# A change to a kernel

A Trainium2 kernel in Tile. Each change is traced through the code before it is run; then its result is given, and at the end why.

## The inputs

From the reference program:

~~~python
D_MODEL = 2048
BATCH = 1
SEQ = 512
DEPTH = 1
DEC_BATCH = 8
DEC_SEQ = 1
PAST_LEN = 4096
PAGE_SIZE = 128
D_A = D_MODEL // 2
HEAD = 64
H_A = D_A // HEAD
LORA_W = 64
LORA_A = 64
D_B = D_MODEL // 2
CONV_K = 31
PLE_DIM = 256
SHIFT_W = 3 * D_A + LORA_W + LORA_A
N_IN = SHIFT_W + D_A + 2 * D_B + D_B + 2 * D_MODEL
RMS_EPS = 1e-6
LN_EPS = 1e-5
GN_EPS = 64e-5
kernel_name = 'rwkv7_conformer_gated_hybrid_step'
_first_inputs = setup_inputs
_narrow_inputs = setup_inputs
~~~

The reference program's inputs, by name, type and shape:

~~~text
x_prompt: float32 [1, 512, 2048]
x_sample: float32 [8, 1, 2048]
state_shift: float32 [1, 8, 3200]
state_wkv: float32 [1, 8, 16, 64, 64]
state_conv: float32 [1, 8, 30, 1024]
p_prompt: float32 [1, 1, 512, 256]
p_sample: float32 [1, 8, 1, 256]
norm_g: float32 [1, 2048]
w_in: float32 [1, 2048, 11392]
shift_mu: float32 [1, 3200]
w0: float32 [1, 1024]
w_lora_b: float32 [1, 64, 1024]
a0: float32 [1, 1024]
a_lora_b: float32 [1, 64, 1024]
k_k: float32 [1, 1024]
k_a: float32 [1, 1024]
r_k: float32 [1, 16, 64]
lnx_g: float32 [1, 1024]
lnx_b: float32 [1, 1024]
w_proj_a: float32 [1, 1024, 2048]
conv_w: float32 [1, 31, 1024]
conv_b: float32 [1, 1024]
cln_g: float32 [1, 1024]
cln_b: float32 [1, 1024]
w_proj_b: float32 [1, 1024, 2048]
w_out: float32 [1, 2048, 2048]
w_ple: float32 [1, 256, 2048]
w_ple_gate: float32 [1, 2048, 2048]
final_g: float32 [2048]
~~~

## The kernel

This version passes the check below.

~~~python
import math
from contextlib import ExitStack
import numpy as np
import concourse.bass as bass
import concourse.tile as tile
from concourse import mybir
F32 = mybir.dt.float32
F32R = mybir.dt.float32r
AF = mybir.ActivationFunctionType
ALU = mybir.AluOpType
AX = mybir.AxisListType
PSUM = bass.MemoryType.PSUM
DRAM = bass.MemoryType.DRAM
P = 128
T = 520
NPR = 512
NS = 8
HF = T // 2
KD = 16
NCH = 8
CDEC = math.exp(-0.5)
RMS_EPS = 1e-6
LN_EPS = 1e-5
GN_EPS = 64e-5
O_MU, O_W0, O_A0, O_KK, O_KA, O_RK, O_LG, O_LB = 0, 25, 33, 41, 49, 57, 65, 73
O_CW, O_CB, O_CG, O_CBB, O_NG, O_FG, N_PRM = 81, 329, 337, 345, 353, 369, 385
C_ID, C_CEN, C_BD, C_ONE, C_GM, C_RM, C_TT, N_CST = 0, 128, 256, 384, 512, 640, 1152, 1408
M_R, M_K, M_V, M_L, M_GA, M_GLA, M_GLB, M_GB, M_SA, M_SB = 0, 8, 16, 24, 25, 33, 41, 49, 57, 73
TILES = [M_L]
for _p in range(8):
    TILES += [M_K + _p, M_R + _p, M_V + _p, M_GA + _p, M_GLB + _p, M_GLA + _p, M_GB + _p]
    TILES += [M_SA + 2 * _p + _i for _i in range(2)]
TILES += [M_SA + _i for _i in range(16, 32)]
def body(nc, tc, a):
    with ExitStack() as es:
        es.enter_context(tc.manual_schedule(engines={mybir.EngineType.PE}))
        pool = lambda name, **k: es.enter_context(tc.tile_pool(name=name, **k))
        cp = pool("cp", bufs=1)
        wp = pool("wp", bufs=3)
        xp = pool("xp", bufs=2 * KD)
        pm = pool("pm", bufs=2, space=PSUM)
        pa = pool("pa", bufs=4, space=PSUM)
        dr = pool("dr", bufs=1, space=DRAM)
        def dtile(name, shape):
            return dr.tile(shape, F32, name=name, tag=name)
        sga_d = dtile("sga_d", [KD, P, T])
        sgb_d = dtile("sgb_d", [KD, P, T])
        oa_d = dtile("oa_d", [8, P, T])
        c_d = dtile("c_d", [8, P, T])
        gb_d = dtile("gb_d", [8, P, T])
        sv_d = dtile("sv_d", [6, NS, 1024])
        os_d = dtile("os_d", [NS, 1024])
        dma = nc.sync.dma_start
        vec, act, gps = nc.vector, nc.scalar.activation, nc.gpsimd
        def tt(eng, out, x, y, op):
            eng.tensor_tensor(out, x, y, op=op)
        def split(x, hi, lo):
            act(hi, x, AF.Copy)
            tt(vec, lo, x, hi.bitcast(F32), ALU.subtract)
        seq = []
        for m in TILES:
            seq += [a["win"][m][:, 0:8], a["win"][m][:, 8:16]]
        for j in range(KD):
            seq += [a["wpa"][j], a["wpb"][j]]
        for j in range(KD):
            seq += [a["wout"][j][:, 0:8], a["wout"][j][:, 8:16]]
        for j in range(KD):
            seq += [a["wpg"][j][:, 0:8], a["wpg"][j][:, 8:16], a["wpl"][j]]
        loaded, ready = [], []
        def load():
            n = len(loaded)
            if n < len(seq):
                kc = seq[n].shape[1]
                w = wp.tile([P, 8, P], F32, name="w", bufs=2)
                dma(out=w[:, :kc], in_=seq[n])
                loaded.append(w[:, :kc])
        def prepare():
            n = len(ready)
            w = loaded[n]
            kc = w.shape[1]
            wh = wp.tile([P, 8, P], F32R, name="wh", bufs=3)
            wl = wp.tile([P, 8, P], F32R, name="wl", bufs=3)
            ready.append((wh, wl))
            for k in range(0, kc, 4):
                ks = slice(k, min(k + 4, kc))
                split(w[:, ks], wh[:, ks], wl[:, ks])
                yield 3
        used = [0]
        gens = []
        def start(g, first=False):
            gens.insert(0 if first else len(gens), [0, g])
        def tick():
            for e in list(gens):
                if e[0] > 0:
                    e[0] -= 1
                    continue
                try:
                    e[0] = (next(e[1]) or 1) - 1
                except StopIteration:
                    gens.remove(e)
        def gemm(nk, xs):
            o = pm.tile([P, 2, 512], F32, name="mm")
            for k in range(nk):
                if k % 8 == 0:
                    n = used[0]
                    used[0] += 1
                    while len(loaded) < min(n + 4, len(seq)):
                        load()
                    for _ in range(len(ready), min(n + 3, len(loaded))):
                        start(prepare(), True)
                    wh, wl = ready[n]
                xh, xl = xs[k]
                for i, (w, x) in enumerate(((wh, xh), (wh, xl), (wl, xh))):
                    for h in range(2):
                        nc.tensor.matmul(o[:, h, :HF], lhsT=w[:, k % 8, :], rhs=x[:, h * HF:(h + 1) * HF],
                                         start=(k == 0 and i == 0), stop=(k == nk - 1 and i == 2))
                tick()
            return o[:, :, :HF]
        def drain():
            while gens:
                tick()
        v2 = lambda ap: ap.rearrange("p (h t) -> p h t", h=2)
        prm = cp.tile([P, N_PRM], F32, name="prm")
        dma(out=prm, in_=a["prm"])
        col = lambda o, i: prm[:, o + i:o + i + 1]
        nsh = cp.tile([P, 25, 9], F32, name="nsh")
        bvs = cp.tile([P, 8, NS], F32, name="bvs")
        sls = cp.tile([P, 8, NS], F32, name="sls")
        twh = cp.tile([P, T], F32R, name="twh")
        twl = cp.tile([P, T], F32R, name="twl")
        rs = cp.tile([P, T], F32, name="rs")
        sxs = ExitStack()
        sx = sxs.enter_context(tc.tile_pool(name="sx", bufs=1))
        xn, xts = [], []
        for k in range(KD):
            x = sx.tile([P, T], F32, name="x", bufs=16)
            dma(out=x, in_=a["xT"][k])
            xh = xp.tile([P, T], F32R, name="xh", tag="x")
            xl = xp.tile([P, T], F32R, name="xl", tag="x")
            act(xh, x, AF.Copy, scale=col(O_NG, k))
            vec.scalar_tensor_tensor(xl, x, col(O_NG, k), xh.bitcast(F32), op0=ALU.mult, op1=ALU.subtract)
            xn.append((xh, xl))
            xts.append(x)
            if k in (1, 7):
                load()
                for _ in prepare():
                    pass
        cst = cp.tile([P, N_CST], F32, name="cst")
        dma(out=cst, in_=a["cst"])
        muss = cp.tile([P, 25, NS], F32, name="muss")
        dma(out=muss, in_=a["ssT"])
        ident = cst[:, C_ID:C_ID + P]
        cen = cst[:, C_CEN:C_CEN + P]
        bd = cst[:, C_BD:C_BD + P]
        ones = cst[:, C_ONE:C_ONE + P]
        gmask = cst[:, C_GM:C_GM + P]
        rmask = cst[:, C_RM:C_RM + NPR]
        ttinit = cst[:, C_TT:C_TT + 256]
        eps = cp.tile([P, 4], F32, name="eps")
        gps.memset(eps[:, 0:1], RMS_EPS)
        gps.memset(eps[:, 1:2], LN_EPS)
        gps.memset(eps[:, 2:3], GN_EPS)
        cr = cp.tile([P, 3, P], F32R, name="cr")
        bdr, cenr, oner = cr[:, 0, :], cr[:, 1, :], cr[:, 2, :]
        omu = cp.tile([P, 25], F32, name="omu")
        oka = cp.tile([P, 8], F32, name="oka")
        def aux(name="aux"):
            return pa.tile([P, 512], F32, name=name, tag="aux")
        def colsum(lhsT, hi, lo, n):
            out = []
            step = n if n <= 512 else HF
            for h in range(0, n, step):
                o = aux()
                nc.tensor.matmul(o[:, :step], lhsT=lhsT, rhs=hi[:, h:h + step], start=True, stop=False)
                nc.tensor.matmul(o[:, :step], lhsT=lhsT, rhs=lo[:, h:h + step], start=False, stop=True)
                out.append((h, step, o))
            return out
        def stats():
            acc = [None, None]
            for k in range(KD):
                j = int(k % 8 in (1, 4, 6))
                sq = sx.tile([P, T], F32, name=f"sq{j}", bufs=4 - j)
                if j:
                    tt(gps, sq, xts[k], xts[k], ALU.mult)
                else:
                    act(sq, xts[k], AF.Square)
                if acc[j] is None:
                    acc[j] = sq
                else:
                    tt(gps if j else vec, acc[j], acc[j], sq, ALU.add)
            gps.tensor_scalar(omu, prm[:, O_MU:O_MU + 25], -1.0, 1.0, op0=ALU.mult, op1=ALU.add)
            gps.tensor_scalar(oka, prm[:, O_KA:O_KA + 8], -1.0, 1.0, op0=ALU.mult, op1=ALU.add)
            tt(gps, muss, muss, prm[:, O_MU:O_MU + 25].unsqueeze(2).to_broadcast([P, 25, NS]), ALU.mult)
            for i, x in enumerate((bd, cen, ones)):
                act(cr[:, i, :], x, AF.Copy)
            yield 26
            for h in range(2):
                hs = slice(h * HF, (h + 1) * HF)
                o = aux()
                for j in range(2):
                    nc.tensor.matmul(o[:, :HF], lhsT=ones, rhs=acc[j][:, hs], start=(j == 0), stop=(j == 1))
                act(rs[:, hs], o[:, :HF], AF.Sqrt, scale=1.0 / 2048, bias=eps[:, 0:1])
                vec.reciprocal(rs[:, hs], rs[:, hs])
        start(stats())
        o_lora = gemm(16, xn)
        o_k0 = gemm(16, xn)
        sxs.close()
        kqs = ExitStack()
        kq = kqs.enter_context(tc.tile_pool(name="kq", bufs=1, side="right", reuse_waits="tile"))
        gs = ExitStack()
        gp = gs.enter_context(tc.tile_pool(name="gp", bufs=14, reuse_waits="tile"))
        kp = gs.enter_context(tc.tile_pool(name="kp", bufs=1, reuse_waits="tile"))
        def gt(name):
            return gp.tile([P, T], F32, name=name, tag="g")
        def parts(x, n=T):
            hi = gp.tile([P, T], F32R, name="hi", tag="g")[:, :n]
            lo = gp.tile([P, T], F32R, name="lo", tag="g")[:, :n]
            split(x, hi, lo)
            return hi, lo
        def et(name):
            return kp.tile([P, T], F32, name=name, tag="e", bufs=6)
        def scaled(o):
            p = et("p")
            tt(vec, v2(p), o, v2(rs), ALU.mult)
            return p
        def shifted(m, o, out):
            p = scaled(o)
            q = et("q")
            act(q[:, 1:T], p[:, 0:T - 1], AF.Copy, scale=col(O_MU, m))
            gps.tensor_copy(nsh[:, m, :], p[:, 511:520])
            gps.memset(q[:, 0:1], 0.0)
            gps.tensor_copy(q[:, NPR:T], muss[:, m, :])
            vec.scalar_tensor_tensor(out, p, omu[:, m:m + 1], q, op0=ALU.mult, op1=ALU.add)
        def silu(o, out):
            p = scaled(o)
            s = et("sg")
            act(s, p, AF.Sigmoid)
            tt(gps, out, p, s, ALU.mult)
        tw = et("tw")
        shifted(M_L, o_lora, tw)
        act(tw[0:64, :], tw[0:64, :], AF.Tanh)
        split(tw, twh, twl)
        def half(h):
            return slice(64 * h, 64 * h + 64)
        tts = kq.tile([P, NCH, 64], F32, name="tts")
        gps.memset(tts, 0.0)
        d11 = kq.tile([P, NCH, 32], F32, name="d11")
        gps.memset(d11, 0.0)
        flag = {"inv": False, "done": -1}
        def wkv(p, k, box):
            lor = kq.tile([P, P], F32, name="lor")
            dma(out=lor, in_=a["lora"][:, p * P:(p + 1) * P])
            kk = gt("kk")
            act(kk, k, AF.Copy, scale=col(O_KK, p))
            sq = gt("sq")
            act(sq, kk, AF.Square)
            sh, sl_ = parts(sq)
            yield 4
            lorh = kq.tile([P, P], F32R, name="lorh")
            lorl = kq.tile([P, P], F32R, name="lorl")
            split(lor, lorh, lorl)
            yield 2
            sg = gt("sig")
            av = gt("a")
            for j, (out, off) in enumerate(((sg, O_W0), (av, O_A0))):
                js = half(j)
                for h in range(2):
                    hs = slice(h * HF, (h + 1) * HF)
                    o = aux()
                    for i, (w, x) in enumerate(((lorh, twh), (lorh, twl), (lorl, twh))):
                        nc.tensor.matmul(o[:, :HF], lhsT=w[js, :], rhs=x[js, hs], start=(i == 0), stop=(i == 2))
                    act(out[:, hs], o[:, :HF], AF.Sigmoid, bias=col(off, p))
                yield 2
            cs = gt("cs")
            vec.tensor_tensor_scan(cs[:, :NPR], rmask, sg[:, :NPR], initial=0.0, op0=ALU.mult, op1=ALU.add)
            yield 2
            rn = sq
            for h, n, o in colsum(bdr, sh, sl_, T):
                vec.tensor_scalar(rn[:, h:h + n], o[:, :n], 1e-24, None, op0=ALU.max)
            act(rn, rn, AF.Sqrt)
            vec.reciprocal(rn, rn)
            vec.scalar_tensor_tensor(kk, kk, -1.0, rn, op0=ALU.mult, op1=ALU.mult)
            yield 4
            sp = kq.tile([P, 6, NS], F32, name="sp", bufs=2)
            ep = gt("ep").rearrange("p (c t) -> p c t", t=65)
            act(ep[:, :, 1:65], cs[:, :NPR].rearrange("p (c t) -> p c t", t=64), AF.Exp, scale=-CDEC)
            em = cs
            act(em[:, :NPR], cs[:, :NPR], AF.Exp, scale=CDEC)
            act(sp[:, 0, :], sg[:, NPR:], AF.Exp, scale=-CDEC)
            gps.memset(ep[:, :, 0:1], 1.0)
            b = gt("b")
            vec.scalar_tensor_tensor(b, kk, -1.0, av, op0=ALU.mult, op1=ALU.mult)
            kf = av
            gps.tensor_scalar(kf, av, col(O_KA, p), oka[:, p:p + 1], op0=ALU.mult, op1=ALU.add)
            tt(gps, kf, kf, k, ALU.mult)
            while "r" not in box:
                yield 1
            r = box["r"]
            yield 4
            rk = gt("rk")
            vec.scalar_tensor_tensor(rk, r, col(O_RK, p), kf, op0=ALU.mult, op1=ALU.mult)
            rh, rl = parts(rk)
            while "v" not in box or flag["done"] < p - 1:
                yield 1
            v = box["v"]
            bv = gt("bv")
            yield 3
            for h, n, o in colsum(bdr, rh, rl, T):
                tt(vec, bv[:, h:h + n], o[:, :n], v[:, h:h + n], ALU.mult)
            gps.tensor_copy(bvs[:, p, :], bv[:, NPR:])
            suv = kq.tile([P, 2, NCH, 2, 64], F32, name="suv")
            oe = aux().rearrange("p (w x) -> p w x", x=P)
            oo = aux().rearrange("p (w x) -> p w x", x=P)
            for w in range(4):
                nc.tensor.transpose(oe[:, w, :], v[:, w * P:(w + 1) * P], ident)
            for w in range(3):
                nc.tensor.transpose(oo[:, w, :], v[:, 64 + w * P:192 + w * P], ident)
            nc.tensor.transpose(oo[0:64, 3, :], v[:, 448:512], ident)
            nc.tensor.matmul(oo[64:128, 3, 0:64], lhsT=v[0:64, 0:64], rhs=ident[0:64, 0:64], start=True, stop=True)
            def put(out, x):
                n = x.shape[1]
                act(out, x.unsqueeze(2).to_broadcast([64, n, 2, 64]), AF.Copy)
            put(suv[64:128, 0, 1::2], oe[64:128, :, 0:64])
            put(suv[0:64, 1, 0::2], oe[0:64, :, 64:128])
            put(suv[64:128, 0, 2::2], oo[64:128, 0:3, 0:64])
            put(suv[64:128, 0, 0:1], oo[64:128, 3:4, 0:64])
            put(suv[0:64, 1, 1::2], oo[0:64, :, 64:128])
            gps.memset(suv[0:64, 0, 0, 0, :], 0.0)
            gps.memset(suv[64:128, 1, 0, 0, :], 0.0)
            ar = [kq.tile([P, NCH, 2, 64], F32, name=f"ar{h}") for h in range(2)]
            bk = kq.tile([P, NCH, 2, 64], F32, name="bk")
            ch = lambda x: x[:, :NPR].rearrange("p (c t) -> p c t", t=64)
            for h in range(2):
                s = half(h)
                tt(vec, ar[h][s, :, 0, :], ch(kk)[s], ep[s, :, 0:64], ALU.mult)
                tt(gps, ar[h][s, :, 1, :], ch(r)[s], ep[s, :, 1:65], ALU.mult)
                tt(vec, bk[s, :, h, :], ch(b)[s], ch(em)[s], ALU.mult)
                tt(gps, bk[s, :, 1 - h, :], ch(kf)[s], ch(em)[s], ALU.mult)
            for i, x in enumerate((kk, b, kf, r, v)):
                vec.tensor_copy(sp[:, 1 + i, :], x[:, NPR:])
            yield 9
            nb = kq.tile([P, NCH, 2, 64], F32, name="nb")
            f2 = lambda x: x.rearrange("p c a t -> p c (a t)")
            for h in range(2):
                s, u = half(h), half(1 - h)
                for c0 in (0, 4):
                    o = aux().rearrange("p (c x) -> p c x", x=P)
                    for c in range(4):
                        nc.tensor.matmul(o[:, c, :], lhsT=bk[s, c0 + c].rearrange("p a t -> p (a t)"),
                                         rhs=ar[h][s, c0 + c].rearrange("p a t -> p (a t)"), start=True, stop=True)
                    mk = lambda s: gmask[s].unsqueeze(1).to_broadcast([64, 4, P])
                    tt(vec, f2(nb[s, c0:c0 + 4]), o[s], mk(s), ALU.mult)
                    tt(vec, f2(ar[h][u, c0:c0 + 4]), o[u], mk(u), ALU.mult)
                    yield 2
            flag["inv"] = True
            nd = dr.tile([2, NCH, 2, 32, 32], F32, name="nd", tag="nd", bufs=2)
            td = dr.tile([2, NCH, 2, 32, 32], F32, name="td", tag="td", bufs=2)
            for h in range(2):
                for e in range(2):
                    dma(out=nd[h, :, e].rearrange("c s t -> s c t"),
                        in_=nb[h * 64 + e * 32:h * 64 + e * 32 + 32, :, 0, e * 32:e * 32 + 32])
            o = aux()
            nc.tensor.transpose(o[:48, :P], sp.rearrange("p a b -> p (a b)"), ident)
            st = kq.tile([48, P], F32, name="st")
            act(st, o[:48, :P], AF.Copy)
            dma(out=sv_d.rearrange("v b c -> (v b) c")[:, p * P:(p + 1) * P], in_=st)
            bh = bk.rearrange("p c a t -> p c (a t)")
            tt(gps, bh, bh, ep[:, :, 64:65].to_broadcast([P, NCH, P]), ALU.mult)
            ni = kq.tile([P, 32, 32], F32, name="ni")
            for g in range(4):
                dma(out=ni[g * 32:(g + 1) * 32], in_=nd.rearrange("h c e s t -> (h c e) s t"))
            yield 5
            gps.memset(ni.rearrange("p s t -> p (s t)")[:, 0::33], 1.0)
            ti = kq.tile([P, 8, 32], F32, name="ti")
            gps.tensor_scalar(ti.rearrange("p i t -> p (i t)"), ttinit, 1.0, 0.0, op0=ALU.mult, op1=ALU.add)
            yield 5
            bkt = kq.tile([P, NCH, P], F32, name="bkt")
            for c0 in (0, 4):
                o = aux().rearrange("p (c x) -> p c x", x=P)
                for c in range(4):
                    nc.tensor.transpose(o[:, c, :], bh[:, c0 + c, :], ident)
                act(bkt[:, c0:c0 + 4, :], o, AF.Copy)
            for t in range(1, 32):
                tm = kq.tile([P, 8, 32], F32, name="tm", bufs=2)
                tt(vec, tm[:, :, :t + 1], ti[:, :, :t + 1],
                   ni[:, 0:t + 1, t].unsqueeze(1).to_broadcast([P, 8, t + 1]), ALU.mult)
                vec.tensor_reduce(ti[:, :, t], tm[:, :, :t + 1], axis=AX.X, op=ALU.add)
                yield 1
            flag["inv"] = False
            for g in range(4):
                dma(out=td.rearrange("h c e i t -> (h c e) i t")[:, g * 8:(g + 1) * 8, :], in_=ti[g * 32:(g + 1) * 32])
            for h in range(2):
                gps.memset(tts[h * 64:h * 64 + 32, :, 32:64], 0.0)
                for e in range(2):
                    dma(out=tts[h * 64 + e * 32:h * 64 + e * 32 + 32, :, e * 32:e * 32 + 32],
                        in_=td[h, :, e].rearrange("c i t -> i c t"))
                vec.transpose(d11[h * 64:h * 64 + 32], tts[h * 64:h * 64 + 32, :, 0:32])
            yield 15
            o = aux().rearrange("p (c x) -> p c x", x=64)
            for c in range(NCH):
                for h in range(2):
                    s = half(h)
                    nc.tensor.matmul(o[s, c, 0:32], lhsT=nb[s, c, 0, :], rhs=d11[s, c, :], start=True, stop=True)
            yt = kq.tile([P, NCH, 32], F32, name="yt")
            act(yt, o[:, :, 0:32], AF.Copy)
            yield 3
            o = aux().rearrange("p (c x) -> p c x", x=64)
            for c in range(NCH):
                for h in range(2):
                    s = half(h)
                    nc.tensor.matmul(o[h * 64:h * 64 + 32, c, 0:32], lhsT=yt[s, c, :], rhs=tts[s, c, 32:64], start=True, stop=True)
            for h in range(2):
                vec.tensor_copy(tts[h * 64:h * 64 + 32, :, 32:64], o[h * 64:h * 64 + 32, :, 0:32])
            oc = aux("oc").rearrange("p (c x) -> p c x", x=64)
            sf = kq.tile([P, 64], F32, name="sf")
            for c in range(NCH):
                x = aux().rearrange("p (c x) -> p c x", x=64)
                for h in range(2):
                    nc.tensor.matmul(x[half(h), 0, :], lhsT=ar[h][:, c, 0, :], rhs=suv[:, h, c, 0, :], start=True, stop=True)
                for h in range(2):
                    nc.tensor.matmul(oc[half(h), c, :], lhsT=suv[:, h, c, 0, :], rhs=ar[h][:, c, 1, :], start=True, stop=False)
                xs = kq.tile([P, 64], F32, name="xs", bufs=2)
                vec.tensor_copy(xs, x[:, 0, :])
                yield 2
                for h in range(2):
                    s = half(h)
                    nc.tensor.matmul(x[s, 1, :], lhsT=tts[s, c, :], rhs=xs[s, :], start=True, stop=True)
                vec.tensor_copy(suv[0:64, 0, c, 1, :], x[0:64, 1, :])
                act(suv[64:128, 1, c, 1, :], x[64:128, 1, :], AF.Copy)
                yield 2
                for h in range(2):
                    nc.tensor.matmul(x[half(h), 2, :], lhsT=bkt[:, c, h * 64:h * 64 + 64], rhs=suv[:, h, c, 1, :], start=True, stop=True)
                for h in range(2):
                    s = half(h)
                    nc.tensor.matmul(oc[s, c, :], lhsT=suv[s, h, c, 1, :], rhs=nb[s, c, 1, :], start=False, stop=True)
                for h in range(2):
                    s = half(h)
                    out = suv[s, h, c + 1, 0, :] if c + 1 < NCH else sf[s]
                    vec.scalar_tensor_tensor(out, suv[s, h, c, 0, :], ep[s, c, 64:65], x[s, 2, :], op0=ALU.mult, op1=ALU.add)
                yield 2
            flag["done"] = p
            dma(out=a["wkv_p"][p], in_=sf)
            og = gt("og")[:, :NPR]
            yield from gnorm(oc.rearrange("p c x -> p (c x)"), og, NPR)
            sl = box["sl"]
            gps.tensor_copy(sls[:, p, :], sl[:, NPR:])
            act(og, og, AF.Identity, scale=col(O_LG, p), bias=col(O_LB, p))
            tt(gps, og, og, bv[:, :NPR], ALU.add)
            tt(gps, og, og, sl[:, :NPR], ALU.mult)
            dma(out=oa_d[p, :, 0:NPR], in_=og)
        def gnorm(o, og, n):
            oh, ol = parts(o, n)
            yield 3
            (_, _, oc), = colsum(cenr, oh, ol, n)
            sq = gt("sq")[:, :n]
            act(sq, oc[:, :n], AF.Square)
            sh, sl = parts(sq, n)
            yield 4
            (_, _, va), = colsum(bdr, sh, sl, n)
            act(sq, va[:, :n], AF.Sqrt, scale=1.0 / 64, bias=eps[:, 2:3])
            vec.reciprocal(sq, sq)
            tt(vec, og, oc[:, :n], sq, ALU.mult)
            yield 2
        csum = kp.tile([P, T], F32, name="csum")
        def conv(i, u):
            while flag["inv"]:
                yield 1
            sc = kp.tile([P, NS, 31], F32, name="sc")
            dma(out=sc[:, :, 0:30], in_=a["scT"][:, i])
            gps.tensor_copy(sc[:, :, 30], u[:, NPR:])
            dma(out=a["conv_s"][:, i], in_=sc[:, :, 1:31])
            dma(out=a["conv_p"][:, i], in_=u[:, NPR - 30:NPR])
            c = kp.tile([P, T], F32, name="c")
            cw = prm[:, O_CW + 31 * i:O_CW + 31 * i + 31]
            tm = kp.tile([P, NS, 31], F32, name="tm2")
            tt(gps, tm, sc, cw.unsqueeze(1).to_broadcast([P, NS, 31]), ALU.mult)
            yield 4
            vec.tensor_reduce(c[:, NPR:], tm, axis=AX.X, op=ALU.add)
            act(c[:, NPR:], c[:, NPR:], AF.Identity, bias=col(O_CB, i))
            act(c[:, :NPR], u[:, :NPR], AF.Identity, scale=cw[:, 30:31], bias=col(O_CB, i))
            for k in range(30):
                d = 30 - k
                while flag["inv"]:
                    yield 1
                vec.scalar_tensor_tensor(c[:, d:NPR], u[:, 0:NPR - d], cw[:, k:k + 1], c[:, d:NPR], op0=ALU.mult, op1=ALU.add)
                yield 1 + k % 2
            dma(out=c_d[i], in_=c)
            if i == 0:
                gps.tensor_scalar(csum, c, 1.0, 0.0, op0=ALU.mult, op1=ALU.add)
            else:
                tt(gps, csum, csum, c, ALU.add)
        def merge(j):
            p = scaled(gemm(16, xn))
            act(p, p, AF.Sigmoid)
            dma(out=(sga_d[j] if j < 16 else sgb_d[j - 16]), in_=p)
        def samples():
            sv = gp.tile([P, 6, 64], F32, name="sv", tag="g")
            dma(out=sv, in_=sv_d.rearrange("v b (h j) -> (b h) v j", j=64))
            oso = kp.tile([P, 64], F32, name="oso")
            bc8 = lambda i: sv[:, i, :].unsqueeze(1).to_broadcast([P, 8, 64])
            for i0 in range(0, 64, 8):
                s0 = gp.tile([P, 8, 64], F32, name="s0", tag="g")
                dma(out=s0, in_=a["swkv"][:, i0:i0 + 8, :])
                t1 = gp.tile([P, 8, 64], F32, name="t1", tag="g")
                sa = kp.tile([P, 8], F32, name="sa", bufs=2)
                tt(gps, t1, s0, bc8(1), ALU.mult)
                vec.tensor_reduce(sa, t1, axis=AX.X, op=ALU.add)
                tt(gps, s0, s0, bc8(0), ALU.mult)
                tt(vec, t1, sa.unsqueeze(2).to_broadcast([P, 8, 64]), bc8(2), ALU.mult)
                tt(vec, s0, s0, t1, ALU.add)
                tt(vec, t1, sv[:, 5, i0:i0 + 8].unsqueeze(2).to_broadcast([P, 8, 64]), bc8(3), ALU.mult)
                tt(gps, s0, s0, t1, ALU.add)
                dma(out=a["wkv_s"][:, i0:i0 + 8, :], in_=s0)
                tt(gps, t1, s0, bc8(4), ALU.mult)
                vec.tensor_reduce(oso[:, i0:i0 + 8], t1, axis=AX.X, op=ALU.add)
                yield 8
            dma(out=os_d.rearrange("b (h i) -> (b h) i", i=64), in_=oso)
            ost = [gp.tile([NS, 512], F32, name="ost", tag="g") for _ in range(2)]
            for h in range(2):
                dma(out=ost[h], in_=os_d[:, h * 512:(h + 1) * 512])
            yield 10
            o = aux()
            for p in range(8):
                nc.tensor.transpose(o[:, p * NS:(p + 1) * NS], ost[p // 4][:, p % 4 * P:(p % 4 + 1) * P], ident[:NS, :NS])
            og = gt("ogs")[:, :64]
            yield from gnorm(o[:, :64], og, 64)
            oa = og.rearrange("p (a b) -> p a b", b=NS)
            bc = lambda off: prm[:, off:off + 8].unsqueeze(2).to_broadcast([P, 8, NS])
            tt(vec, oa, oa, bc(O_LG), ALU.mult)
            tt(vec, oa, oa, bc(O_LB), ALU.add)
            tt(vec, oa, oa, bvs, ALU.add)
            tt(vec, oa, oa, sls, ALU.mult)
            dma(out=oa_d[:, :, NPR:].rearrange("a p b -> p a b"), in_=oa)
        cbs = []
        def lnorm():
            mean = gt("mean")
            for h, n, o in colsum(oner, *parts(csum), T):
                act(mean[:, h:h + n], o[:, :n], AF.Copy, scale=1.0 / 1024)
            yield 2
            vs = None
            for i in range(8):
                c = gt("c")
                dma(out=c, in_=c_d[i])
                tt(vec, c, c, mean, ALU.subtract)
                sq = et("sq")
                act(sq, c, AF.Square)
                if vs is None:
                    vs = sq
                else:
                    tt(vec, vs, vs, sq, ALU.add)
                cbs.append(c)
                yield 2
            yield 3
            rl = gt("rl")
            vh, vl = parts(vs)
            yield 2
            for h, n, o in colsum(oner, vh, vl, T):
                act(rl[:, h:h + n], o[:, :n], AF.Sqrt, scale=1.0 / 1024, bias=eps[:, 1:2])
            vec.reciprocal(rl, rl)
            yield 6
            for i in range(8):
                c = cbs[i]
                tt(vec, c, c, rl, ALU.mult)
                act(c, c, AF.Identity, scale=col(O_CG, i), bias=col(O_CBB, i))
                s = et("sg")
                act(s, c, AF.Sigmoid)
                tt(vec, c, c, s, ALU.mult)
                g = et("gb")
                dma(out=g, in_=gb_d[i])
                tt(gps, c, c, g, ALU.mult)
                yield 3
        mj = 0
        for p in range(8):
            box = {}
            k = gt("k")
            shifted(M_K + p, gemm(16, xn) if p else o_k0, k)
            start(wkv(p, k, box))
            for m0, nm in ((M_R, "r"), (M_V, "v")):
                o = gemm(16, xn)
                x = gt(nm)
                shifted(m0 + p, o, x)
                box[nm] = x
            o = gemm(16, xn)
            sl = gt("sl")
            silu(o, sl)
            box["sl"] = sl
            s = scaled(gemm(16, xn))
            act(s, s, AF.Sigmoid)
            tt(gps, s, s, rs, ALU.mult)
            o = gemm(16, xn)
            u = kp.tile([P, T], F32, name="u", bufs=2)
            tt(vec, v2(u), o, v2(s), ALU.mult)
            start(conv(p, u))
            o = gemm(16, xn)
            s = et("gb")
            silu(o, s)
            dma(out=gb_d[p], in_=s)
            for _ in range(2):
                merge(mj)
                mj += 1
        dma(out=a["shift"], in_=nsh)
        while gens:
            merge(mj)
            mj += 1
        print("merges left after wkv:", 32 - mj)
        kqs.close()
        start(samples())
        start(lnorm())
        yp = pool("yp", bufs=16, side="right", reuse_waits="tile")
        def reload(i, pl, tag):
            x = et("y")
            dma(out=x, in_=oa_d[i])
            return hl(pl, x, tag)
        def hl(pl, x, tag):
            hi = pl.tile([P, T], F32R, name="hi", tag=tag)
            lo = pl.tile([P, T], F32R, name="lo", tag=tag)
            split(x, hi, lo)
            return hi, lo
        while mj < 32:
            merge(mj)
            mj += 1
        print("left", len(gens))
        drain()
        ya = [reload(i, yp, "y") for i in range(8)]
        yb = [hl(xp, cbs[i], "x") for i in range(8)]
        gs.close()
        g2 = pool("g2", bufs=16, reuse_waits="tile")
        sp2 = pool("sp2", bufs=8, reuse_waits="tile")
        def st(name):
            return sp2.tile([P, T], F32, name=name, tag="s")
        ms = []
        for j in range(KD):
            s1, s2 = st("s1"), st("s2")
            dma(out=s1, in_=sga_d[j])
            dma(out=s2, in_=sgb_d[j])
            tt(vec, v2(s1), gemm(8, ya), v2(s1), ALU.mult)
            tt(vec, v2(s2), gemm(8, yb), v2(s2), ALU.mult)
            tt(gps, s1, s1, s2, ALU.add)
            ms.append(hl(xp, s1, "x") if j < 8 else hl(g2, s1, "m"))
        hs = []
        for j in range(KD):
            x = st("x")
            dma(out=x, in_=a["xT"][j])
            tt(vec, v2(x), gemm(16, ms), v2(x), ALU.add)
            hs.append(hl(xp, x, "x") if j < 8 else hl(yp, x, "y"))
        ps = []
        for k in range(2):
            x = st("p")
            dma(out=x, in_=a["pT"][k])
            ps.append(hl(xp, x, "x"))
        acc = st("acc")
        h2 = []
        for j in range(KD):
            o = gemm(16, hs)
            s = st("s")
            act(v2(s), o, AF.Sigmoid)
            tt(vec, v2(s), gemm(2, ps), v2(s), ALU.mult)
            h = g2.tile([P, T], F32, name="h2", tag="m")
            tt(gps, h, hs[j][0].bitcast(F32), hs[j][1].bitcast(F32), ALU.add)
            tt(vec, h, h, s, ALU.add)
            h2.append(h)
            if j == 0:
                act(acc, h, AF.Square)
            else:
                sq = st("sq")
                act(sq, h, AF.Square)
                tt(vec, acc, acc, sq, ALU.add)
        rf = st("rf")
        acch = hl(sp2, acc, "s")
        for h, n, o in colsum(oner, *acch, T):
            act(rf[:, h:h + n], o[:, :n], AF.Sqrt, scale=1.0 / 2048, bias=eps[:, 0:1])
            vec.reciprocal(rf[:, h:h + n], rf[:, h:h + n])
        for j in range(KD):
            y = h2[j]
            vec.scalar_tensor_tensor(y, y, col(O_FG, j), rf, op0=ALU.mult, op1=ALU.mult)
            dma(out=a["y"][j], in_=y)
def arrange(i):
    c = np.ascontiguousarray
    f = np.float32
    tiles = lambda w, n: c(np.asarray(w).reshape(n, P, -1, P).transpose(2, 1, 0, 3))
    ch = lambda v: np.asarray(v).reshape(-1, P).T
    g = {}
    g["win"] = tiles(i["w_in"][0], 16)
    g["wpa"] = tiles(i["w_proj_a"][0], 8)
    g["wpb"] = tiles(i["w_proj_b"][0], 8)
    g["wout"] = tiles(i["w_out"][0], 16)
    g["wpg"] = tiles(i["w_ple_gate"][0], 16)
    g["wpl"] = tiles(i["w_ple"][0], 2)
    x = np.concatenate([i["x_prompt"][0], i["x_sample"][:, 0]], 0)
    g["xT"] = c(x.T.reshape(KD, P, T))
    p = np.concatenate([i["p_prompt"][0, 0], i["p_sample"][0, :, 0]], 0)
    g["pT"] = c(p.T.reshape(2, P, T))
    cw = np.asarray(i["conv_w"])[0].T.reshape(8, P, 31).transpose(1, 0, 2).reshape(P, 248)
    g["prm"] = c(np.concatenate([ch(i["shift_mu"]), ch(i["w0"]), ch(i["a0"]), ch(i["k_k"]), ch(i["k_a"]), ch(i["r_k"]),
                                 ch(i["lnx_g"]), ch(i["lnx_b"]), cw, ch(i["conv_b"]), ch(i["cln_g"]), ch(i["cln_b"]),
                                 ch(i["norm_g"]), ch(i["final_g"])], 1))
    g["lora"] = c(np.concatenate([i["w_lora_b"][0], i["a_lora_b"][0]], 0))
    g["ssT"] = c(np.asarray(i["state_shift"])[0].reshape(NS, 25, P).transpose(2, 1, 0))
    g["scT"] = c(np.asarray(i["state_conv"])[0].reshape(NS, 30, 8, P).transpose(3, 2, 0, 1))
    g["swkv"] = c(np.asarray(i["state_wkv"])[0].reshape(P, 64, 64))
    r = np.arange(P)
    e = np.eye(P, dtype=f)
    bd = (r[:, None] // 64 == r[None, :] // 64).astype(f)
    t = np.arange(64)
    gm = np.concatenate([(r[:, None] % 64 < t), (r[:, None] % 64 <= t)], 1).astype(f)
    rm = np.broadcast_to((np.arange(NPR) % 64 != 0).astype(f), (P, NPR))
    ti = ((r[:, None, None] // 32 * 8 + np.arange(8)[None, :, None]) == np.arange(32)[None, None, :]).astype(f).reshape(P, 256)
    g["cst"] = c(np.concatenate([e, e - bd / f(64), bd, np.ones((P, P), f), gm, rm, ti], 1))
    return g
SHAPES = {"y": (KD, P, T), "shift": (P, 25, 9), "wkv_p": (8, P, 64), "conv_p": (P, 8, 30),
          "wkv_s": (P, 64, 64), "conv_s": (P, 8, NS, 30)}
def gather(r):
    c = np.ascontiguousarray
    y = np.asarray(r["y"]).reshape(2048, T).T
    sh = np.asarray(r["shift"]).transpose(2, 1, 0).reshape(9, 3200)
    return (c(y[:NPR])[None], c(y[NPR:])[:, None],
            c(sh[0:1])[None],
            c(np.asarray(r["wkv_p"]).reshape(16, 64, 64).transpose(0, 2, 1))[None, None],
            c(np.asarray(r["conv_p"]).transpose(2, 1, 0).reshape(30, 1024))[None, None],
            c(sh[1:9])[None],
            np.asarray(r["wkv_s"]).reshape(1, NS, 16, 64, 64),
            c(np.asarray(r["conv_s"]).transpose(2, 3, 1, 0).reshape(NS, 30, 1024))[None])
def kernel(**inputs):
    import concourse.bacc as bacc
    from concourse.bass_utils import run_bass_kernel_spmd
    arrays = arrange({k: np.asarray(v) for k, v in inputs.items()})
    nc = bacc.Bacc("TRN2", target_bir_lowering=False, num_devices=1)
    a = {k: nc.dram_tensor("in_" + k, v.shape, F32, kind="ExternalInput").ap() for k, v in arrays.items()}
    for k, s in SHAPES.items():
        a[k] = nc.dram_tensor("out_" + k, s, F32, kind="ExternalOutput").ap()
    with tile.TileContext(nc) as tc:
        body(nc, tc, a)
    r = run_bass_kernel_spmd(nc, [{"in_" + k: v for k, v in arrays.items()}], core_ids=[0])
    return gather({k: r.results[0]["out_" + k] for k in SHAPES})
~~~

## The check

Each version is built for the chip and then run in the instruction-level simulator with its race detector on. The run must end, and the outputs must be finite and agree with the reference within bounds. A version can fail by a data race, a semaphore race, a deadlock, NaN or inf, wrong values, a read of memory that it has not written, or a refusal by the build. The simulator fills memory that was never written with NaN and refuses most reads of bytes that still belong to an earlier tile. Tile gives a tile its slot at its first write; tiles of one tag take their slots in the order in which the code first writes them, while other ready work may be reordered; a deadlock over slots is found when the kernel is built.

## Change 1, to the kernel above

~~~diff
--- before.py
+++ after.py
@@ -72,7 +72,9 @@
             if n < len(seq):
                 kc = seq[n].shape[1]
                 w = wp.tile([P, 8, P], F32, name="w", bufs=2)
-                dma(out=w[:, :kc], in_=seq[n])
+                for k in range(0, kc, 4 if n == 0 else 8):
+                    ks = slice(k, min(k + (4 if n == 0 else 8), kc))
+                    dma(out=w[:, ks], in_=seq[n][:, ks])
                 loaded.append(w[:, :kc])
         def prepare():
             n = len(ready)
@@ -120,8 +122,12 @@
             while gens:
                 tick()
         v2 = lambda ap: ap.rearrange("p (h t) -> p h t", h=2)
+        eps = cp.tile([P, 4], F32, name="eps")
+        for i, v in enumerate((RMS_EPS, LN_EPS, GN_EPS, 0.0)):
+            vec.memset(eps[:, i:i + 1], v)
+        act(eps[:, 3:4], eps[:, 0:1], AF.Copy)
         prm = cp.tile([P, N_PRM], F32, name="prm")
-        dma(out=prm, in_=a["prm"])
+        dma(out=prm[:, O_NG:], in_=a["prm"][:, O_NG:])
         col = lambda o, i: prm[:, o + i:o + i + 1]
         nsh = cp.tile([P, 25, 9], F32, name="nsh")
         bvs = cp.tile([P, 8, NS], F32, name="bvs")
@@ -141,7 +147,7 @@
             vec.scalar_tensor_tensor(xl, x, col(O_NG, k), xh.bitcast(F32), op0=ALU.mult, op1=ALU.subtract)
             xn.append((xh, xl))
             xts.append(x)
-            if k in (1, 7):
+            if k in (0, 6):
                 load()
                 for _ in prepare():
                     pass
@@ -156,10 +162,7 @@
         gmask = cst[:, C_GM:C_GM + P]
         rmask = cst[:, C_RM:C_RM + NPR]
         ttinit = cst[:, C_TT:C_TT + 256]
-        eps = cp.tile([P, 4], F32, name="eps")
-        gps.memset(eps[:, 0:1], RMS_EPS)
-        gps.memset(eps[:, 1:2], LN_EPS)
-        gps.memset(eps[:, 2:3], GN_EPS)
+        dma(out=prm[:, :O_NG], in_=a["prm"][:, :O_NG])
         cr = cp.tile([P, 3, P], F32R, name="cr")
         bdr, cenr, oner = cr[:, 0, :], cr[:, 1, :], cr[:, 2, :]
         omu = cp.tile([P, 25], F32, name="omu")
@@ -246,7 +249,7 @@
         gps.memset(tts, 0.0)
         d11 = kq.tile([P, NCH, 32], F32, name="d11")
         gps.memset(d11, 0.0)
-        flag = {"inv": False, "done": -1}
+        flag = {"inv": None, "done": -1, "conv": 0, "cb": False}
         def wkv(p, k, box):
             lor = kq.tile([P, P], F32, name="lor")
             dma(out=lor, in_=a["lora"][:, p * P:(p + 1) * P])
@@ -255,11 +258,11 @@
             sq = gt("sq")
             act(sq, kk, AF.Square)
             sh, sl_ = parts(sq)
-            yield 4
+            yield 5
             lorh = kq.tile([P, P], F32R, name="lorh")
             lorl = kq.tile([P, P], F32R, name="lorl")
             split(lor, lorh, lorl)
-            yield 2
+            yield 3
             sg = gt("sig")
             av = gt("a")
             for j, (out, off) in enumerate(((sg, O_W0), (av, O_A0))):
@@ -273,7 +276,7 @@
                 yield 2
             cs = gt("cs")
             vec.tensor_tensor_scan(cs[:, :NPR], rmask, sg[:, :NPR], initial=0.0, op0=ALU.mult, op1=ALU.add)
-            yield 2
+            yield 4
             rn = sq
             for h, n, o in colsum(bdr, sh, sl_, T):
                 vec.tensor_scalar(rn[:, h:h + n], o[:, :n], 1e-24, None, op0=ALU.max)
@@ -304,7 +307,7 @@
                 yield 1
             v = box["v"]
             bv = gt("bv")
-            yield 3
+            yield 8
             for h, n, o in colsum(bdr, rh, rl, T):
                 tt(vec, bv[:, h:h + n], o[:, :n], v[:, h:h + n], ALU.mult)
             gps.tensor_copy(bvs[:, p, :], bv[:, NPR:])
@@ -352,7 +355,6 @@
                     tt(vec, f2(nb[s, c0:c0 + 4]), o[s], mk(s), ALU.mult)
                     tt(vec, f2(ar[h][u, c0:c0 + 4]), o[u], mk(u), ALU.mult)
                     yield 2
-            flag["inv"] = True
             nd = dr.tile([2, NCH, 2, 32, 32], F32, name="nd", tag="nd", bufs=2)
             td = dr.tile([2, NCH, 2, 32, 32], F32, name="td", tag="td", bufs=2)
             for h in range(2):
@@ -364,13 +366,15 @@
             st = kq.tile([48, P], F32, name="st")
             act(st, o[:48, :P], AF.Copy)
             dma(out=sv_d.rearrange("v b c -> (v b) c")[:, p * P:(p + 1) * P], in_=st)
+            if p == 7:
+                start(rest())
             bh = bk.rearrange("p c a t -> p c (a t)")
             tt(gps, bh, bh, ep[:, :, 64:65].to_broadcast([P, NCH, P]), ALU.mult)
             ni = kq.tile([P, 32, 32], F32, name="ni")
             for g in range(4):
                 dma(out=ni[g * 32:(g + 1) * 32], in_=nd.rearrange("h c e s t -> (h c e) s t"))
             yield 5
-            gps.memset(ni.rearrange("p s t -> p (s t)")[:, 0::33], 1.0)
+            vec.memset(ni.rearrange("p s t -> p (s t)")[:, 0::33], 1.0)
             ti = kq.tile([P, 8, 32], F32, name="ti")
             gps.tensor_scalar(ti.rearrange("p i t -> p (i t)"), ttinit, 1.0, 0.0, op0=ALU.mult, op1=ALU.add)
             yield 5
@@ -384,9 +388,9 @@
                 tm = kq.tile([P, 8, 32], F32, name="tm", bufs=2)
                 tt(vec, tm[:, :, :t + 1], ti[:, :, :t + 1],
                    ni[:, 0:t + 1, t].unsqueeze(1).to_broadcast([P, 8, t + 1]), ALU.mult)
-                vec.tensor_reduce(ti[:, :, t], tm[:, :, :t + 1], axis=AX.X, op=ALU.add)
+                last = vec.tensor_reduce(ti[:, :, t], tm[:, :, :t + 1], axis=AX.X, op=ALU.add)
                 yield 1
-            flag["inv"] = False
+            flag["inv"] = last.ins
             for g in range(4):
                 dma(out=td.rearrange("h c e i t -> (h c e) i t")[:, g * 8:(g + 1) * 8, :], in_=ti[g * 32:(g + 1) * 32])
             for h in range(2):
@@ -395,7 +399,7 @@
                     dma(out=tts[h * 64 + e * 32:h * 64 + e * 32 + 32, :, e * 32:e * 32 + 32],
                         in_=td[h, :, e].rearrange("c i t -> i c t"))
                 vec.transpose(d11[h * 64:h * 64 + 32], tts[h * 64:h * 64 + 32, :, 0:32])
-            yield 15
+            yield 27
             o = aux().rearrange("p (c x) -> p c x", x=64)
             for c in range(NCH):
                 for h in range(2):
@@ -411,6 +415,7 @@
                     nc.tensor.matmul(o[h * 64:h * 64 + 32, c, 0:32], lhsT=yt[s, c, :], rhs=tts[s, c, 32:64], start=True, stop=True)
             for h in range(2):
                 vec.tensor_copy(tts[h * 64:h * 64 + 32, :, 32:64], o[h * 64:h * 64 + 32, :, 0:32])
+            yield 4
             oc = aux("oc").rearrange("p (c x) -> p c x", x=64)
             sf = kq.tile([P, 64], F32, name="sf")
             for c in range(NCH):
@@ -437,7 +442,7 @@
                     s = half(h)
                     out = suv[s, h, c + 1, 0, :] if c + 1 < NCH else sf[s]
                     vec.scalar_tensor_tensor(out, suv[s, h, c, 0, :], ep[s, c, 64:65], x[s, 2, :], op0=ALU.mult, op1=ALU.add)
-                yield 2
+                yield 3
             flag["done"] = p
             dma(out=a["wkv_p"][p], in_=sf)
             og = gt("og")[:, :NPR]
@@ -463,8 +468,7 @@
             yield 2
         csum = kp.tile([P, T], F32, name="csum")
         def conv(i, u):
-            while flag["inv"]:
-                yield 1
+            yield 8
             sc = kp.tile([P, NS, 31], F32, name="sc")
             dma(out=sc[:, :, 0:30], in_=a["scT"][:, i])
             gps.tensor_copy(sc[:, :, 30], u[:, NPR:])
@@ -478,47 +482,63 @@
             vec.tensor_reduce(c[:, NPR:], tm, axis=AX.X, op=ALU.add)
             act(c[:, NPR:], c[:, NPR:], AF.Identity, bias=col(O_CB, i))
             act(c[:, :NPR], u[:, :NPR], AF.Identity, scale=cw[:, 30:31], bias=col(O_CB, i))
+            while flag["inv"] is None:
+                yield 1
+            behind, flag["inv"] = flag["inv"], None
             for k in range(30):
                 d = 30 - k
-                while flag["inv"]:
-                    yield 1
-                vec.scalar_tensor_tensor(c[:, d:NPR], u[:, 0:NPR - d], cw[:, k:k + 1], c[:, d:NPR], op0=ALU.mult, op1=ALU.add)
+                with tc.issue_after(behind) if k == 0 else ExitStack():
+                    vec.scalar_tensor_tensor(c[:, d:NPR], u[:, 0:NPR - d], cw[:, k:k + 1], c[:, d:NPR], op0=ALU.mult, op1=ALU.add)
                 yield 1 + k % 2
             dma(out=c_d[i], in_=c)
             if i == 0:
                 gps.tensor_scalar(csum, c, 1.0, 0.0, op0=ALU.mult, op1=ALU.add)
             else:
                 tt(gps, csum, csum, c, ALU.add)
+            flag["conv"] += 1
         def merge(j):
             p = scaled(gemm(16, xn))
             act(p, p, AF.Sigmoid)
             dma(out=(sga_d[j] if j < 16 else sgb_d[j - 16]), in_=p)
+        def sample(sv, bc8, oso, blocks, i0):
+            s0 = blocks[i0 // 8]
+            t1 = gp.tile([P, 8, 64], F32, name="t1", tag="g")
+            t2 = gp.tile([P, 8, 64], F32, name="t2", tag="g")
+            sa = kp.tile([P, 8], F32, name="sa", bufs=2)
+            tt(gps, t1, s0, bc8(1), ALU.mult)
+            tt(gps, s0, s0, bc8(0), ALU.mult)
+            tt(gps, t2, sv[:, 5, i0:i0 + 8].unsqueeze(2).to_broadcast([P, 8, 64]), bc8(3), ALU.mult)
+            yield 3
+            vec.tensor_reduce(sa, t1, axis=AX.X, op=ALU.add)
+            tt(vec, t1, sa.unsqueeze(2).to_broadcast([P, 8, 64]), bc8(2), ALU.mult)
+            tt(vec, t1, t1, t2, ALU.add)
+            tt(vec, s0, s0, t1, ALU.add)
+            dma(out=a["wkv_s"][:, i0:i0 + 8, :], in_=s0)
+            tt(gps, t2, s0, bc8(4), ALU.mult)
+            yield 3
+            vec.tensor_reduce(oso[:, i0:i0 + 8], t2, axis=AX.X, op=ALU.add)
+            yield 1
         def samples():
             sv = gp.tile([P, 6, 64], F32, name="sv", tag="g")
             dma(out=sv, in_=sv_d.rearrange("v b (h j) -> (b h) v j", j=64))
             oso = kp.tile([P, 64], F32, name="oso")
             bc8 = lambda i: sv[:, i, :].unsqueeze(1).to_broadcast([P, 8, 64])
+            blocks = []
             for i0 in range(0, 64, 8):
                 s0 = gp.tile([P, 8, 64], F32, name="s0", tag="g")
                 dma(out=s0, in_=a["swkv"][:, i0:i0 + 8, :])
-                t1 = gp.tile([P, 8, 64], F32, name="t1", tag="g")
-                sa = kp.tile([P, 8], F32, name="sa", bufs=2)
-                tt(gps, t1, s0, bc8(1), ALU.mult)
-                vec.tensor_reduce(sa, t1, axis=AX.X, op=ALU.add)
-                tt(gps, s0, s0, bc8(0), ALU.mult)
-                tt(vec, t1, sa.unsqueeze(2).to_broadcast([P, 8, 64]), bc8(2), ALU.mult)
-                tt(vec, s0, s0, t1, ALU.add)
-                tt(vec, t1, sv[:, 5, i0:i0 + 8].unsqueeze(2).to_broadcast([P, 8, 64]), bc8(3), ALU.mult)
-                tt(gps, s0, s0, t1, ALU.add)
-                dma(out=a["wkv_s"][:, i0:i0 + 8, :], in_=s0)
-                tt(gps, t1, s0, bc8(4), ALU.mult)
-                vec.tensor_reduce(oso[:, i0:i0 + 8], t1, axis=AX.X, op=ALU.add)
-                yield 8
+                blocks.append(s0)
+                if i0 < 16:
+                    continue
+                yield from sample(sv, bc8, oso, blocks, i0 - 16)
+            yield from sample(sv, bc8, oso, blocks, 48)
+            yield from sample(sv, bc8, oso, blocks, 56)
+            yield 4
             dma(out=os_d.rearrange("b (h i) -> (b h) i", i=64), in_=oso)
             ost = [gp.tile([NS, 512], F32, name="ost", tag="g") for _ in range(2)]
             for h in range(2):
                 dma(out=ost[h], in_=os_d[:, h * 512:(h + 1) * 512])
-            yield 10
+            yield 14
             o = aux()
             for p in range(8):
                 nc.tensor.transpose(o[:, p * NS:(p + 1) * NS], ost[p // 4][:, p % 4 * P:(p % 4 + 1) * P], ident[:NS, :NS])
@@ -533,42 +553,63 @@
             dma(out=oa_d[:, :, NPR:].rearrange("a p b -> p a b"), in_=oa)
         cbs = []
         def lnorm():
+            yield 6
+            ch, cl = parts(csum)
+            for i in range(4):
+                c = gt("c")
+                dma(out=c, in_=c_d[i])
+                cbs.append(c)
+            yield 5
             mean = gt("mean")
-            for h, n, o in colsum(oner, *parts(csum), T):
+            for h, n, o in colsum(oner, ch, cl, T):
                 act(mean[:, h:h + n], o[:, :n], AF.Copy, scale=1.0 / 1024)
-            yield 2
+            yield 3
             vs = None
             for i in range(8):
-                c = gt("c")
-                dma(out=c, in_=c_d[i])
+                c = cbs[i]
                 tt(vec, c, c, mean, ALU.subtract)
                 sq = et("sq")
                 act(sq, c, AF.Square)
+                if i < 4:
+                    x = gt("c")
+                    dma(out=x, in_=c_d[i + 4])
+                    cbs.append(x)
+                yield 2
                 if vs is None:
                     vs = sq
                 else:
                     tt(vec, vs, vs, sq, ALU.add)
-                cbs.append(c)
-                yield 2
-            yield 3
-            rl = gt("rl")
             vh, vl = parts(vs)
-            yield 2
+            yield 4
+            rl = mean
             for h, n, o in colsum(oner, vh, vl, T):
                 act(rl[:, h:h + n], o[:, :n], AF.Sqrt, scale=1.0 / 1024, bias=eps[:, 1:2])
             vec.reciprocal(rl, rl)
-            yield 6
-            for i in range(8):
-                c = cbs[i]
-                tt(vec, c, c, rl, ALU.mult)
-                act(c, c, AF.Identity, scale=col(O_CG, i), bias=col(O_CBB, i))
-                s = et("sg")
-                act(s, c, AF.Sigmoid)
-                tt(vec, c, c, s, ALU.mult)
-                g = et("gb")
-                dma(out=g, in_=gb_d[i])
-                tt(gps, c, c, g, ALU.mult)
-                yield 3
+            yield 7
+            prev = None
+            for i in range(9):
+                if i < 8:
+                    c = cbs[i]
+                    g = et("gb")
+                    dma(out=g, in_=gb_d[i])
+                    tt(vec, c, c, rl, ALU.mult)
+                    act(c, c, AF.Identity, scale=col(O_CG, i), bias=col(O_CBB, i))
+                    s = et("sg")
+                    act(s, c, AF.Sigmoid)
+                    yield 2
+                if prev:
+                    c1, g1, s1 = prev
+                    tt(vec, c1, c1, s1, ALU.mult)
+                    tt(gps, c1, c1, g1, ALU.mult)
+                prev = (c, g, s)
+                yield 1
+        def rest():
+            yield 12
+            yield from samples()
+            while flag["conv"] < 8:
+                yield 1
+            yield from lnorm()
+            flag["cb"] = True
         mj = 0
         for p in range(8):
             box = {}
@@ -599,13 +640,11 @@
                 merge(mj)
                 mj += 1
         dma(out=a["shift"], in_=nsh)
-        while gens:
+        while flag["done"] < 7:
             merge(mj)
             mj += 1
         print("merges left after wkv:", 32 - mj)
         kqs.close()
-        start(samples())
-        start(lnorm())
         yp = pool("yp", bufs=16, side="right", reuse_waits="tile")
         def reload(i, pl, tag):
             x = et("y")
~~~

### Trace

1. The diff, in order.
- `load()`: block 0 arrives as two DMAs, every other block as one; tag `w`, 2 slots.
- `eps` moves up, is written by VectorE, and column 3 is written by an ACT Copy.
- `prm`: columns 353:385 load first, columns 0:353 after `cst`.
- First two weight blocks: at k 0 and 6 instead of 1 and 7.
- `flag`: `inv` becomes an instruction or None; `conv` and `cb` are added.
- `wkv`: yields lengthened, diagonal memset of `ni` moved to VectorE, `start(rest())` added at p == 7.
- `conv`: a leading `yield 8`, one wait for `inv`, `issue_after` on the first tap, a counter.
- `sample`/`samples`: prefetched `s0` blocks and a new tile `t2` (tag `g`, 14 slots).
- `lnorm`: `c` prefetched by four, `rl` aliases `mean`, gated loop with `prev`.
- `rest()` runs samples, then lnorm. The final loop waits on `flag["done"] < 7`, and both `start` calls after `kqs.close()` disappear.

2. Weight loads. For n = 0, kc = 8 gives slices 0:4 and 4:8. For n > 0 and kc = 8 the slice is 0:8; for `wpl`, kc = 2 gives 0:2. Every byte of `w[:, :kc]` is written. At k = 0 and k = 6 one load and one prepare each occur, so both `w` slots are used as before the first gemm. Closed by `ks = slice(k, min(k + (4 if n == 0 else 8), kc))`.

3. `eps` and `prm`. Columns 0 to 3 are memset, then `act(eps[:, 3:4], eps[:, 0:1], AF.Copy)` reads column 0, already written. Before the second `prm` DMA only `col(O_NG, k)` is read, columns 353:369, inside the first DMA. `omu`, `oka` and `muss` read low columns inside `stats()`, which starts after `dma(out=prm[:, :O_NG], ...)`. Closed.

4. Tick arithmetic. Each 16-step gemm gives 16 ticks, and `yield n` resumes n ticks later. One p has 7 gemms and 2 merges, so 144 ticks. With S_p the start of `wkv(p)`: box r is set at S+16, v at S+32, and `conv(p)` starts at S+80. In `wkv`, segments run at 0, 5, 8, 10, 12, 16, 20, 24, then wait for v. Let V be the tick on which that wait ends. From V: +8 (suv, ar, bk), +17, four times 2 to +25 (nd, sv_d, rest), +30, +35, 31 inversion trips to +66 (`inv` set), +93, +96, +100, eight chunks of 7 to +156 (`done`), then gnorm 3+4+2 to +165.

5. Can an `inv` value be overwritten before a conv takes it, which would loop the build for ever? V_0 = 32. V_p waits for `done` of p-1, so V_p = 32 + 156p, and `inv` is set at 98 + 156p. `conv(p)` reaches its wait at 144p + 92. p = 0: 92 against 98. p = 3: 524 against 566. p = 7: 1100 against 1190. Each conv is already waiting, and each value is taken once by `behind, flag["inv"] = flag["inv"], None`. The tap loop takes 45 ticks, so conv 6 ends near 1079 and conv 7 writes its `c` at 1100; the single slot is free. The count reaches 8 near 1235. No build loop.

6. Merge count. The main loop ends at 1136 with mj = 16. `done` becomes 7 at tick 1280, so ten more merges run, to mj = 26, below 32. The indices into `sgb_d` and `seq` stay in range. Closed.

7. `rest()` starts at V_7 + 25 inside `wkv(7)`, after the p = 7 DMA into `sv_d`. So the `sv` read sees all eight column groups. Its `g` tiles: `ep`, `bv` and `sl` are live from wkv, plus `sv`, up to three `s0`, `t1` and `t2`: 9 of 14. No excess there.

8. What else does `samples()` read that `wkv(7)` writes? Its tail has `tt(vec, oa, oa, bvs, ALU.add)` and `tt(vec, oa, oa, sls, ALU.mult)`. `bvs[:, 7, :]` is written at V+8 by `gps.tensor_copy(bvs[:, p, :], bv[:, NPR:])`, well before. `sls[:, 7, :]` is written only by `gps.tensor_copy(sls[:, p, :], sl[:, NPR:])`, which follows `yield from gnorm(...)`, at V+165.
The reader: `rest` first runs at V+26, then `yield 12` gives V+38. Loop trips i0 = 0 and 8 `continue`; trips 16 to 56 run six samples, and two more follow, each 3+3+1 = 7 ticks, 56 in all: V+94. `yield 4` gives V+98, `yield 14` V+112, gnorm 9 ticks V+121. The multiply by `sls` is therefore traced at V+121, 44 ticks ahead of the write at V+165. In absolute ticks, about 1245 against 1289.

9. Is there a gate that holds the reader? `samples` has no test of `flag["done"]`, and `rest` tests only `flag["conv"]`, after samples. Is there another writer of `sls`? It is allocated as `sls = cp.tile([P, 8, NS], F32, name="sls")`, with no memset, and only `wkv` writes it, one p each. Does dependency tracking help? It follows the traced order: the later copy becomes a write after a read and is held behind the multiply, so no schedule lets the value arrive in time. The old code ran `while gens: merge(mj)` to the end of `wkv(7)` before `start(samples())`; that wait went with the removed lines. The last 8 of 64 columns of `sls` are never written when read. They lie in the bufs=1 pool `cp`, opened first, whose tile belongs to no earlier tag. The memory holds the NaN fill, which would go through `oa` into `oa_d` and `y`.

10. Remaining places. `csum` is read in `lnorm` after the conv count reaches 8, all eight written. `cbs` gets four tiles, then `i + 4` appended before index i + 4 is used. In the last loop at i = 8, `prev` is the `(c, g, s)` of i = 7, so each block is finished once. `rl = mean` overwrites `mean` after the last subtract. `vec.memset` of the strided diagonal of `ni` is a float32 SBUF write. These close.

11. Weighing. The weight split, the `inv` hand-over and the slots hold by the counts above. The read of `sls[:, 7, :]` 44 ticks before its only write is certain on every schedule, because it is fixed in traced order. The forecast is a read of never-written memory, with NaN as its consequence downstream.

Verdict before the run: it reads memory that it has not written, or goes out of bounds (chance of passing: 4 in 100).

### Result

The version read memory that it had not written, or went out of bounds.

~~~text
RuntimeError: Attempt to read data for sbuf tensor sls_91 (id: 10) accessed memory that's partially uninitialized
~~~

## Trying a fix

Steps 8 and 9 found it: `sls_91` is the tile `sls`, whose slice 7 is written at V+165 and read by `samples()` at V+121. The write has to move ahead of the reader; the main loop, right after `silu(o, sl)`, does that for every p.

~~~diff
--- before.py
+++ after.py
@@ -449,5 +449,4 @@
             yield from gnorm(oc.rearrange("p c x -> p (c x)"), og, NPR)
             sl = box["sl"]
-            gps.tensor_copy(sls[:, p, :], sl[:, NPR:])
             act(og, og, AF.Identity, scale=col(O_LG, p), bias=col(O_LB, p))
             tt(gps, og, og, bv[:, :NPR], ALU.add)
@@ -626,4 +625,5 @@
             silu(o, sl)
             box["sl"] = sl
+            gps.tensor_copy(sls[:, p, :], sl[:, NPR:])
             s = scaled(gemm(16, xn))
             act(s, s, AF.Sigmoid)
~~~

All eight copies are now traced in the main loop, before the multiply by `sls`, so tracking orders them as write before read. `sl` keeps its last use in `wkv`, so no `g` lifetime grows and no tile is added. `bvs` is already written at V+8. What remains is a second fault that the stopped run hid, perhaps in `lnorm` beside the tail of `wkv(7)`, where the count of `g` tiles reaches 14 of 14. Chance of passing: 89 in 100.

The patched version passed the check.

The pass confirms that the traced order was the fault, and no second fault showed in this check; the patched version was not run on a chip. The move cures the fault, adds no wait for `wkv(7)` to end, and gives up no part of the change. The copy could also stand in `wkv` just before `if p == 7:`, outside that branch so that every p makes it, with `sl = box["sl"]` moved up in front of it: even for p = 0, tick 57 comes after `box["sl"]` is set at 48.

## Why change 1 failed

The rule that decides it comes from the code and the check: dependencies follow the traced order, so a write traced later cannot feed an earlier read. Before the change, `while gens:` ran `wkv(7)` to its end ahead of `start(samples())`. A chip would be harmed as well (not run): the multiply would take whatever SBUF held for the sample columns of pair 7.

The trace in hindsight. Step 8 decided it, with step 9 closing off another writer or gate. Steps 5 and 6 also hold on a recount: each `inv` value is set after its conv waits, and ten merges leave mj at 26. The patched version keeps the weight split, the `inv` hand-over and the lifetimes of the `g` tiles, so its pass settles those doubts for the check only. That NaN would reach `y` was not run: the checker stopped at the read.

To carry over. When a generator is started from inside another one instead of after it has drained, list every buffer the new one reads and compare the traced tick of each read with that of the writes whose values it needs, including writes in the tail of the starting generator.
